# A change to a kernel

A Trainium2 kernel in raw Bass. Each change is traced through the code before it is run; then its result is given, and at the end why.

## The inputs

From the reference program:

~~~python
D_MODEL = 1024
BATCH = 1
SEQ = 512
DEPTH = 2
HEAD_DIM = 64
N_HEADS = D_MODEL // HEAD_DIM
N_KV_HEADS = 4
GRID_W = 64
NA_ROWS_MAX = 8
NA_COLS = 16
WINDOW = 128
BLOCK = 128
N_BUCKETS = 32
MAX_EXACT = 8
MAX_DISTANCE = 128
D_FF = 4 * D_MODEL
N_MIXERS = 2
N_A_LAYERS = (DEPTH + 1) // 2
N_B_LAYERS = DEPTH // 2
EPS = 1e-6
kernel_name = "hybrid_natten_swa_sqrelu_encoder"
_drawn_inputs = setup_inputs
def setup_inputs(seed: int = 0) -> dict:
    key = jax.random.key(seed)
    ks = jax.random.split(key, 14)
    f32 = jnp.float32
    D = D_MODEL
    kvd = N_KV_HEADS * HEAD_DIM
    res_scale = (2 * DEPTH) ** -0.5
    return {
        "x": jax.random.normal(ks[0], (BATCH, SEQ, D), f32),
        "mix_norm": 1.0 + 0.01 * jax.random.normal(ks[1], (DEPTH, D), f32),
        "mlp_norm": 1.0 + 0.01 * jax.random.normal(ks[2], (DEPTH, D), f32),
        "final_norm": 1.0 + 0.01 * jax.random.normal(ks[3], (D,), f32),
        "na_w_qkv": jax.random.normal(ks[4], (N_A_LAYERS, D, 3 * D), f32) * D ** -0.5,
        "na_rpb": 0.1 * jax.random.normal(ks[5], (N_A_LAYERS, N_HEADS, 2 * NA_ROWS_MAX - 1, 2 * NA_COLS - 1), f32),
        "na_w_o": jax.random.normal(ks[6], (N_A_LAYERS, D, D), f32) * D ** -0.5 * res_scale,
        "swa_w_qkv": jax.random.normal(ks[7], (N_B_LAYERS, D, D + 2 * kvd), f32) * D ** -0.5,
        "swa_sinks": 0.5 * jax.random.normal(ks[8], (N_B_LAYERS, N_HEADS), f32),
        "swa_w_o": jax.random.normal(ks[9], (N_B_LAYERS, D, D), f32) * D ** -0.5 * res_scale,
        "t5_rel_table": 0.1 * jax.random.normal(ks[10], (N_BUCKETS, N_HEADS), f32),
        "mlp_w_in": jax.random.normal(ks[11], (DEPTH, D, D_FF), f32) * D ** -0.5,
        "mlp_w_out": jax.random.normal(ks[12], (DEPTH, D_FF, D), f32) * D_FF ** -0.5 * res_scale,
    }
def setup_inputs(seed=0):
    import zlib
    import numpy as np
    out = dict(_drawn_inputs(seed))
    spreads = {}
    factors = {'mix_norm': 8.0,
     'mlp_norm': 6.749,
     'final_norm': 36.432,
     'na_rpb': 7.66,
     'swa_sinks': 8.0,
     't5_rel_table': 33.43}
    for name, (base, spread) in spreads.items():
        noise = np.random.default_rng([zlib.crc32(name.encode()), seed]).standard_normal(out[name].shape)
        drawn = base * np.exp(spread * noise) if base else spread * noise
        out[name] = __import__('jax').numpy.asarray(drawn.astype(out[name].dtype))
    for name, factor in factors.items():
        out[name] = (out[name] * factor).astype(out[name].dtype)
    return out
~~~

## The kernel

This version passes the check below. Parts that the changes do not touch are left out, as marked.

~~~python
import numpy as np
from contextlib import ExitStack
import concourse.bass as bass
from concourse import mybir
F32 = mybir.dt.float32
F32R = mybir.dt.float32r
ALU = mybir.AluOpType
ACT = mybir.ActivationFunctionType
P = 128
D, SEQ, FF = 1024, 512, 4096
HD, HEADS, KV = 64, 16, 4
ROWS, COLS = 8, 64
NA_COLS = 16
KT = D // P
PAIRS = HEADS // 2
QT = SEQ // P
BLOCKS = 8
CHUNK = BLOCKS * P
HALF = FF // 2 // P
EPS = 1e-6
LOWEST = -3.0e38
QC = COLS // QT
# ... lines 23 to 26 left out
RPB_R, RPB_C = 2 * ROWS - 1, 2 * NA_COLS - 1
PITCH = 64
BIAS_RUN = (ROWS - 1) * PITCH + BIASC
SW_FIRST = [0, 4, 1, 2, 3, 5]
SW_BLOCKS = [(0, 2), (0, 3), (1, 3), (2, 2)]
# ... lines 32 to 34 left out
UNIT = 6 * P
CH_NA, CH_NAO, CH_MLP0 = 0, 24, 32
CH_SW, CH_SWO, CH_MLP1 = 96, 108, 116
CHUNKS = 180
GR_NA, GR_NAO, GR_MLP0, GR_SW, GR_SWO, GR_MLP1 = 0, 24, 32, 80, 92, 100
# ... lines 40 to 45 left out
NA_EARLY = [(0, 8), (8, 14), (14, 20)]
SPLIT_AFTER = {0: 5, 2: 6, 4: 7, 6: 8, 7: 9}
UNITS_NA = 2 * PAIRS
TI_NA, TI_MLP0, TI_SW, TI_MLP1 = 0, 16, 48, 58
NORMS = 5
class At:
    def __init__(self, a, b=0, i=None):
        self.a, self.b, self.i = a, b, i
    def __add__(self, n):
        return At(self.a + n, self.b, self.i)
    def __mul__(self, n):
        return At(self.a * n, self.b * n, self.i)
    @property
    def v(self):
        return self.a if self.i is None or self.b == 0 else self.i * self.b + self.a
    @property
    def half(self):
        return At(self.a // 2, self.b // 2, self.i)
    @property
    def odd(self):
# ... lines 66 to 71 stand in the diff
            return ctx.enter_context(nc.sbuf_tensor(name, shape, dt))
        def sem(name):
            return ctx.enter_context(nc.semaphore(name))
# ... lines 75 to 78 left out
        u_hi, u_lo = sb("u_hi", [P, HALF, SEQ], F32R), sb("u_lo", [P, HALF, SEQ], F32R)
        k_hi, k_lo = sb("k_hi", [P, 2, SEQ], F32R), sb("k_lo", [P, 2, SEQ], F32R)
        v_parts = sb("v_parts", [P, 8, 2, 2, HD], F32R)
        v_quarters = v_parts[:].rearrange("p n h t d -> p n (h t) d")
        v_hi, v_lo = v_quarters[:, :, 0:4:3, :], v_quarters[:, :, 1:3, :]
        o_raw, o_tok = sb("o_raw", [P, 2, 2, HD]), sb("o_tok", [P, 2, 2, HD])
        pt_parts = sb("pt_parts", [P, 2, 8, P], F32R)
        pt_hi, pt_lo = pt_parts[:, 0, :, :], pt_parts[:, 1, :, :]
        bias = sb("bias_pairs", [P, 2, 2, ROWS * PITCH])
        probs = sb("probs", [P, 2 * UNIT])
        vT = sb("vT", [P, SEQ])
# ... lines 90 to 97 left out
        ident, ones = sb("ident", [P, P]), sb("ones", [P, P])
# ... lines 99 to 103 left out
        nmax, rsum = sb("nmax", [P, 2, QT]), sb("rsum", [P, 2, QT])
        esink, rden = sb("esink", [P, 2, QT]), sb("rden", [P, 2, 2, 2, 1])
# ... lines 106 to 108 left out
        acc = [ctx.enter_context(nc.psum_tensor(f"acc{n}", [P, SEQ], F32)) for n in range(2)]
        s_ps = ctx.enter_context(nc.psum_tensor("s_ps", [P, 2, 512], F32))
        pt_ps = ctx.enter_context(nc.psum_tensor("pt_ps", [P, 8, P], F32))
        om_ps = ctx.enter_context(nc.psum_tensor("om_ps", [P, 2, QT, P], F32))
        o_ps, misc_ps = om_ps[:, 0, :, :], om_ps[:, 1, :, :]
# ... lines 114 to 117 left out
        na_bias_landed = [sem("na_bias_landed0"), sem("na_bias_landed1")]
        t5_bias_landed = [sem("t5_bias_landed0"), sem("t5_bias_landed1")]
        y_stored, sinks_placed, rpb_reversed = sem("y_stored"), sem("sinks_placed"), sem("rpb_reversed")
        filled, pool_filled, ident_made = sem("filled"), sem("pool_filled"), sem("ident_made")
        t5_product, t5_cleared, t5_made = sem("t5_product"), sem("t5_cleared"), sem("t5_made")
        nsink_made = sem("nsink_made")
        w_hi_made, w_split, w_used = sem("w_hi_made"), sem("w_split"), sem("w_used")
        acc_taken = sem("acc_taken")
        early_done = sem("early_done")
        squared, tile_hi, tile_split = sem("squared"), sem("tile_hi"), sem("tile_split")
        x_prepared, h_split, sq_cleared = sem("x_prepared"), sem("h_split"), sem("sq_cleared")
        keys_doubled = sem("keys_doubled")
        idle_made, h_low, first_hi = sem("idle_made"), sem("h_low"), sem("first_hi")
        first_rstd_done, first_rstd_made = sem("first_rstd_done"), sem("first_rstd_made")
        stat_done, std_made, rstd_made = sem("stat_done"), sem("std_made"), sem("rstd_made")
# ... lines 133 to 139 stand in the diff
        first_logits, first_queries_hi = sem("first_logits"), sem("first_queries_hi")
        o_hi_made, o_split = sem("o_hi_made"), sem("o_split")
        y_made = sem("y_made")
        last_rstd_done = sem("last_rstd_done")
        half_tokens = [slice(0, SEQ // 2), slice(SEQ // 2, SEQ)]
# ... lines 145 to 149 left out
        def f32(ap):
            return ap.bitcast(F32)
# ... lines 152 to 161 left out
        def flat(t):
            return t.rearrange("p a b -> p (a b)")
        def rpb_rows(heads, r):
            first = rpb_dram[heads, 1 + PITCH * r:]
# ... lines 166 to 171 left out
        TOP, BOTTOM = slice(0, HD), slice(HD, P)
        na_probs = probs[:, 0:QT * ROWS * WC].rearrange("p (j n) -> p j n", j=QT)
        HEAD_ROWS = (TOP, BOTTOM)
# ... lines 175 to 180 left out
        def sw_probs(n, hh):
            blocks = SW_BLOCKS[n][1]
            at = (n % 2) * UNIT + blocks * P * hh
            return probs[:, at:at + blocks * P]
        def first_square(k):
            return probs[:, SEQ * (k % 3):SEQ * (k % 3 + 1)]
        def half_tiles(t, g):
# ... lines 188 to 193 stand in the diff
            return misc_ps if g else o_ps
        def sw_unit(p, n):
            return p * 4 + (UNITS_NA + n)
        block = ctx.enter_context(nc.Block())
        @block.sync
        def _(sp):
            def load_weights(c, place=None):
# ... lines 201 to 206 stand in the diff
            sp.dma_start(rpb_in[:], rpb).then_inc(rpb_landed, 16)
            load_weights(At(1))
            for k in range(2, KT):
                sp.dma_start(x[:, k, :], xT[k]).then_inc(x_landed[k], 16)
            load_weights(At(2))
            load_weights(At(3))
            with sp.Fori(2, CH_SW // 2) as i:
                for n in range(2):
# ... lines 215 to 221 stand in the diff
                sp.wait_ge(y_made, k + 1)
                sp.dma_start(out[k][:, half_tokens[0]], x[:, k, half_tokens[0]]).then_inc(y_stored, 16)
            for k in range(0, KT, 2):
                sp.wait_ge(y_made, KT + k + 2)
                sp.dma_start(out[k:k + 2, :, half_tokens[1]].rearrange("k p t -> p k t"),
                             x[:, k:k + 2, half_tokens[1]]).then_inc(y_stored, 16)
            sp.wait_ge(y_stored, 16 * (KT + KT // 2))
        @block.gpsimd
        def _(pool):
            nc.gpsimd.memset(rpb_pad[:], 0.0).then_inc(pool_filled, 1)
            nc.gpsimd.memset(ident[:], 0.0).then_inc(pool_filled, 1)
# ... lines 233 to 237 left out
            first = PITCH - NA_COLS - RPB_C
# ... lines 239 to 248 left out
            def masked_bias(pair, g):
# ... lines 250 to 253 left out
                for i in range(4):
                    rows, j = bias_rows(pair.odd, i // 2), 2 * g + i % 2
# ... lines 256 to 259 left out
            def split_weights(c):
                pool.wait_ge(w_hi_made, c + 1)
                pool.wait_ge(w_split, c)
                nc.gpsimd.tensor_tensor(w_lo[:, c % 2, :], w_raw[:, c % 2, :], f32(w_hi[:, c % 2, :]),
                                        ALU.subtract).then_inc(w_split, 1)
            def load_t5_bias(pair):
                heads = bass.ds((pair * 2).v, 2)
                for a in range(P // QC):
                    at = P - QC - QC * a
# ... lines 269 to 317 left out
        def _(pe):
# ... lines 319 to 326 left out
            def part(c, g, tile, ks, k0=0, first=True, last=True, taken=False, bank=None, weights=None):
                hi, lo = weights or (w_hi[:, c.odd, :], w_lo[:, c.odd, :])
                bank = acc[g.odd][:] if bank is None else bank
# ... lines 330 to 340 left out
            def early_part(ch, gr, heads_before, start, stop):
                heads = 0
                for n in range(start, stop):
                    (g, k), c, b = EARLY_BLOCKS[n], n // BLOCKS, slice(n % BLOCKS * P, (n % BLOCKS + 1) * P)
                    if n % BLOCKS == 0:
                        pe.wait_ge(w_split, ch + c + 1)
                    if k == 0 and g < 2:
                        pe.wait_ge(acc_taken, gr + g - 1)
                    if k == 0 and g == 2:
                        pe.wait_ge(logits_made, UNITS_NA + (4 * PAIRS if heads_before else 0))
                    if 2 * (k + 1) > heads:
                        heads = 2 * (k + 1)
                        pe.wait_ge(o_split, heads_before + heads)
                    bank = acc[g][:] if g < 2 else s_ps[:, g - 2, :]
                    odd = (ch + c) % 2
                    ins = product(bank, (w_hi[:, odd, b], w_lo[:, odd, b]), u_tile(k), k == 0, k == KT - 1)
                    if n % BLOCKS == BLOCKS - 1:
                        ins.then_inc(w_used, 1)
                    elif k == KT - 1:
                        ins.then_inc(early_done, 1)
# ... lines 361 to 397 left out
            def head_products(dst, queries, keys):
                parts = (((u_hi, k_hi), True, False), ((u_hi, k_lo), False, False), ((u_lo, k_hi), False, True))
# ... lines 400 to 414 left out
            def na_transpose(p, g):
                unit = p * 2 + g
                pe.wait_ge(probs_made, (unit + 1).v)
                if unit.a >= 1:
                    pe.wait_ge(pt_split, unit.v)
                for j in range(QT):
                    for b in range(2):
# ... lines 422 to 445 stand in the diff
                unit = p * 2 + g
                pe.wait_ge(pt_split, (unit + 1).v)
                pe.wait_ge(v_split, (p * 2 + 2).v)
# ... lines 449 to 456 left out
                ins.then_inc(pv_done, 1)
# ... lines 458 to 466 left out
            def na_step(m, dense=True):
                p, c, g = m + -1, m * 3 + CH_NA, m * 3 + GR_NA
                def dense_part(n, first=0, last=KT):
                    if dense:
                        part(c + n, g + n, h_tile, ALL[first:last])
                    else:
                        start, stop = NA_EARLY[n]
                        early_part(CH_NAO, GR_NAO, 0, start + first, min(start + last, stop))
# ... lines 475 to 481 left out
                na_scores(p, 1)
                dense_part(1)
                na_values(p, 0)
# ... lines 485 to 495 stand in the diff
                                     stop=True).then_inc(t5_product, 1)
                early_part(ch, gr, heads_before, LAST_OUT, len(EARLY_BLOCKS))
                for n in range(2):
                    pe.wait_ge(acc_taken, gr + n + 1)
                    part(At(ch + EARLY + n), At(gr + EARLY + n), u_tile, ALL, taken=True)
                for n in range(2, 4):
                    part(At(ch + EARLY + n), At(gr + EARLY + n), u_tile, ALL)
            def last_group(split):
                pe.wait_ge(tile_split, split + HALF)
                for n, t in enumerate(half_tokens):
                    pe.wait_ge(acc_taken, LAST_G + n - 1)
                    bank = acc[1 - n][:, t]
                    for c in range(2):
                        if n == 0:
                            pe.wait_ge(w_split, CHUNKS - 1 + c)
# ... lines 511 to 565 left out
            def sw_scores(p, n):
                if n == 0:
                    first = p.a == 0 and p.b == 0
                    pe.wait_ge(tile_split, TI_SW + 2 if first else (p + (TI_SW + 3)).v)
                    pe.wait_ge(keys_doubled, 2 if first else 4)
                pe.wait_ge(logits_made, sw_unit(p, n).v)
                kb, nb = SW_BLOCKS[n]
                for hh in range(2):
                    queries, keys = q_stack(p.odd, hh)[:, P * n:P * (n + 1)], slice(P * kb, P * (kb + nb))
                    nc.tensor.matmul(s_ps[:, hh, 0:nb * P], queries, k_stack_hi(p.odd, hh)[:, keys], start=True, stop=False)
                    ins = nc.tensor.matmul(s_ps[:, hh, 0:nb * P], queries, k_stack_lo(p.odd, hh)[:, keys], start=False,
                                           stop=True)
                ins.then_inc(scores_done, 1)
            def sw_transpose(p, n):
# ... lines 580 to 600 stand in the diff
                    pe.wait_ge(v_split, UNITS_NA + 1)
                transpose_v([vT[:, b * P:(b + 1) * P] for b in range(QT)])
            def sw_step(m, before=True, last=None):
                p, c, g = m + -1, m + (CH_SW + 4), m + (GR_SW + 4)
                def dense_part(n):
                    if last == 8:
                        early_part(CH_SWO, GR_SWO, HEADS, n + 4, n + 5)
                    elif n < 4:
                        part(c, g, h_tile, [4 + n])
                    elif last == 7:
                        early_part(CH_SWO, GR_SWO, HEADS, n - 4, n - 3)
                    else:
                        part(c + 1, g + 1, h_tile, [n - 4])
# ... lines 614 to 629 stand in the diff
            pe.wait_ge(ident_made, 1)
            first_groups()
            na_step(At(1))
            with pe.Fori(0, 3) as i:
# ... lines 634 to 640 stand in the diff
            part(At(CH_SW + 2), At(GR_SW + 2), h_tile, ALL)
            part(At(CH_SW + 3), At(GR_SW + 3), h_tile, range(4))
            sw_v_blocks(0)
            part(At(CH_SW + 3), At(GR_SW + 3), h_tile, range(4, 8))
# ... lines 645 to 649 left out
            pe.wait_ge(v_split, UNITS_NA + 2)
            sw_step(At(1), before=False)
            with pe.Fori(0, 2) as i:
                for n in range(2):
                    sw_step(At(2 + n, 2, i))
            sw_step(At(6))
# ... lines 656 to 666 stand in the diff
            def split_weights(c):
                if c.a >= 2:
                    act.wait_ge(w_used, (c + -1).v)
                act.wait_ge(w_landed[c.odd], ((c.half + 1) * 16).v)
                nc.scalar.copy(w_hi[:, c.odd, :], w_raw[:, c.odd, :]).then_inc(w_hi_made, 1)
# ... lines 672 to 681 left out
            def gain_of(n, k):
                at = k + KT * n
# ... lines 684 to 704 left out
            def tile_high(g, e, dst, square=None, order=None):
# ... lines 706 to 710 left out
                if order is not None:
                    dst, src = order[0](dst), order[1](src)
                nc.scalar.copy(dst, src).then_inc(tile_hi, 1)
            def queries_high(m):
                first = m.a == 0 and m.b == 0
                act.wait_ge(acc_taken, GR_SW + 2 if first else (m + (GR_SW + 5)).v)
                src = scaled[:, 1 if first else m.odd, :]
                nc.scalar.copy(q_stack(m.odd, 0)[TOP, :], src[TOP, :]).then_inc(first_queries_hi, 1)
                nc.scalar.copy(q_stack(m.odd, 1)[BOTTOM, :], src[BOTTOM, :]).then_inc(tile_hi, 1)
# ... lines 720 to 726 left out
            def v_high(batch, dst):
                act.wait_ge(vt_done, (batch + 1).v)
                nc.scalar.copy(dst, misc_ps[:].rearrange("p n (h d) -> p n h d", h=2)).then_inc(v_hi_made, 1)
# ... lines 730 to 732 left out
            def pt_high(unit, blocks):
                act.wait_ge(pt_done, (unit + 1).v)
                nc.scalar.copy(pt_hi[:, 0:blocks, :], pt_ps[:, 0:blocks, :]).then_inc(pt_hi_made, 1)
# ... lines 736 to 787 left out
            def output_projection(ch, gr, norm):
                split_weights(At(ch + EARLY))
                for k in range(KT):
                    prepare_x(norm, At(k), lambda: act.wait_ge(acc_taken, gr + k + 1))
                    if k in SPLIT_AFTER:
                        split_weights(At(ch + SPLIT_AFTER[k]))
                load_sqrt()
# ... lines 795 to 841 left out
            def sw_exp(p, n, hh):
# ... lines 843 to 845 left out
                else:
                    act.wait_ge(logits_made, (sw_unit(p, n) + 1).v)
# ... lines 848 to 850 left out
            def sw_sinks(p, g):
                if g == 0:
                    act.wait_ge(sinks_placed, (p + 1).v)
                for hh in range(2):
                    s = slice(2 * hh, 2 * hh + 2)
# ... lines 856 to 882 stand in the diff
            split_weights(At(0))
            act.wait_ge(gain_landed, 16)
            for k in range(KT):
# ... lines 886 to 902 left out
            deviation(2)
            split_weights(At(CH_SW + 2))
            keys_high(0)
# ... lines 906 to 916 stand in the diff
                    sw_step(At(2 + n, 2, i))
            sw_step(At(8), dense=False)
            sw_pt_high(At(7), 3)
            sw_o_high(At(7), 0)
# ... lines 921 to 925 left out
        def _(dve):
            def split_weights(c):
                dve.wait_ge(w_hi_made, (c + 1).v)
                nc.vector.tensor_tensor(w_lo[:, c.odd, :], w_raw[:, c.odd, :], f32(w_hi[:, c.odd, :]),
                                        ALU.subtract).then_inc(w_split, 1)
            def clear_squares(n):
                nc.vector.memset(sqsum[:], 0.0).then_inc(sq_cleared, 1)
            def finish_x(n, k):
# ... lines 934 to 942 left out
                nc.vector.tensor_tensor(sqsum[:], sqsum[:], probs[:, SEQ * k.odd:SEQ * (k.odd + 1)],
                                        ALU.add).then_inc(h_split, 1)
            def reciprocal_deviation(n):
                dve.wait_ge(std_made, n + 1)
                nc.vector.reciprocal(rstd[:], rstd[:]).then_inc(rstd_made, 1)
                dve.wait_ge(rstd_made, n + 1)
            def scale(c, g, dst, factor, op=ALU.mult, order=lambda t: t, bank=None):
                bank = acc[g.odd][:] if bank is None else bank
                dve.wait_ge(w_used, (c + 1).v)
                nc.vector.scalar_tensor_tensor(out=dst, in0=order(bank), scalar=factor,
                                               in1=order(rstd[:]), op0=op, op1=ALU.mult).then_inc(acc_taken, 1)
            def scale_tile(c, g, e, factor, op=ALU.mult):
                if e.a >= 2:
                    dve.wait_ge(tile_split, (e + -1).v)
                scale(c, g, scaled[:, e.odd, :], factor, op)
            def tile_low(e, dst, hi, order=(lambda t: t, lambda t: t)):
# ... lines 959 to 982 stand in the diff
                nc.vector.reciprocal(dens_of(rden, g), rsum[:, g, :]).then_inc(den_made, 1)
            def na_o_sum(p, g):
                unit = p * 2 + g
                dve.wait_ge(pv_done, (unit + 1).v)
                dve.wait_ge(o_shifted, (unit + 1).v)
                if unit.a >= 1:
                    dve.wait_ge(o_split, unit.v)
                nc.vector.tensor_tensor(o_t[TOP, :, :], om_ps[TOP, :, 0, :], o_far[TOP, :, :], ALU.add)
                nc.vector.tensor_tensor(o_t[BOTTOM, :, :], om_ps[BOTTOM, :, 3, :], o_far[BOTTOM, :, :],
                                        ALU.add).then_inc(o_added, 1)
                dve.wait_ge(o_added, (unit + 1).v)
                nc.vector.tensor_tensor(o_t[TOP, :, :], om_ps[TOP, :, 1, :], o_t[TOP, :, :], ALU.add)
                nc.vector.tensor_tensor(o_t[BOTTOM, :, :], om_ps[BOTTOM, :, 2, :], o_t[BOTTOM, :, :],
                                        ALU.add).then_inc(o_summed, 1)
# ... lines 997 to 1028 left out
            def first_tiles():
# ... lines 1030 to 1032 left out
                nc.vector.reciprocal(first_std[:], first_std[:]).then_inc(rstd_made, 1)
# ... lines 1034 to 1040 left out
            def na_step(m, dense=True, before=True):
                p, c, g = m + -1, m * 3 + CH_NA, m * 3 + GR_NA
                na_logits(p, 0)
                if not before:
                    split_weights(c + 1)
                else:
                    na_o_sum(p + -1, 1)
# ... lines 1048 to 1060 stand in the diff
                    tile_low(e, u_lo[:, 8 + m.odd, :], u_hi[:, 8 + m.odd, :], (in_tiles, by_tile))
                    e = m * 2 + (TI_NA + 1)
                    scale_tile(c + 1, g + 1, e, 1.0)
                    split_weights(c + 3)
# ... lines 1065 to 1076 left out
            def add_early(ch, done_before, k):
# ... lines 1078 to 1081 left out
                bank = acc[k][:] if k < 2 else s_ps[:, k - 2, :]
                nc.vector.tensor_tensor(x[:, k, :], bank, x[:, k, :], ALU.add).then_inc(acc_taken, 1)
            def output_projection(ch, gr, norm):
                def add(k):
                    if k < EARLY:
                        add_early(ch, 0 if norm == 1 else EARLY - 1, k)
                    else:
                        add_to_x(At(ch + k), At(gr + k), At(k))
                split_weights(At(ch + EARLY))
                add(0)
                for k in range(KT):
                    if k < EARLY - 1:
                        add(k + 1)
                    elif k >= EARLY:
                        add(k)
                    finish_x(norm, At(k))
                    if k in SPLIT_AFTER:
                        split_weights(At(ch + SPLIT_AFTER[k]))
            def last_norm():
                def add(n):
# ... lines 1102 to 1105 left out
                def reciprocal(n):
                    dve.wait_ge(std_made, NORMS + n)
                    nc.vector.reciprocal(last_std[:, n, :], last_std[:, n, :]).then_inc(rstd_made, 1)
                    dve.wait_ge(last_rstd_done, n + 1)
# ... lines 1110 to 1164 left out
            def sw_logits(p, n):
                unit = sw_unit(p, n)
                dve.wait_ge(scores_done, (unit + 1).v)
                if n == 0:
                    dve.wait_ge(t5_bias_landed[p.odd], ((p.half + 1) * (16 * P // QC)).v)
                    dve.wait_ge(sinks_placed, (p + 1).v)
                dve.wait_ge(pt_done, (unit + -1).v)
                dve.sem_inc(logits_begun, 1)
                kb, nb = SW_BLOCKS[n]
                at = (kb - n + 1) * P
                for hh in range(2):
                    ins = logits(sw_probs(n, hh), s_ps[:, hh, 0:nb * P], bias[:, p.odd, hh, at:at + nb * P], sw_nsink[:, p.odd, hh:hh + 1],
                                 n // 2, 2 * hh + n % 2)
# ... lines 1178 to 1199 stand in the diff
                scale_tile(m + (CH_SW + 4), m + (GR_SW + 4), m + (TI_SW + 2), HD ** -0.5)
            def queries_low(m):
                first = m.a == 0 and m.b == 0
                src = scaled[:, 1 if first else m.odd, :]
                for hh in range(2):
                    if hh == 0:
                        dve.wait_ge(first_queries_hi, (m + 1).v)
                    else:
                        dve.wait_ge(tile_hi, TI_SW + 2 if first else (m + (TI_SW + 3)).v)
                    own, other = HEAD_ROWS[hh], HEAD_ROWS[1 - hh]
                    ins = nc.vector.tensor_tensor(q_stack(m.odd, hh)[other, :], src[own, :],
                                                  f32(q_stack(m.odd, hh)[own, :]), ALU.subtract)
                ins.then_inc(tile_split, 1)
            def keys_low(kv):
                dve.wait_ge(tile_hi, TI_SW + 2 * kv + 1)
                for hh in range(2):
                    own = HEAD_ROWS[hh]
                    ins = nc.vector.tensor_tensor(k_stack_lo(kv, hh)[own, :], scaled[own, 0, :],
                                                  f32(k_stack_hi(kv, hh)[own, :]), ALU.subtract)
                ins.then_inc(tile_split, 1)
# ... lines 1220 to 1243 stand in the diff
            nc.vector.memset(eps[:], EPS).then_inc(filled, 1)
            dve.wait_ge(filled, 1)
            nc.vector.tensor_copy(idle_a[:], ones[:]).then_inc(idle_made, 1)
            nc.vector.tensor_copy(idle_b[:].rearrange("p (a b) -> p a b", a=QT),
                                  ones[:, None, :].to_broadcast([P, QT, P])).then_inc(idle_made, 1)
# ... lines 1249 to 1270 left out
            nc.vector.tensor_scalar(nsink[:], sink[:], -1.0, None, ALU.mult).then_inc(nsink_made, 1)
# ... lines 1272 to 1274 left out
            nc.vector.tensor_copy(t5_row[:, P - 1:P - 1 + RELS], flat(misc_ps[:])[0:HEADS, 0:RELS]).then_inc(t5_made, 1)
# ... lines 1276 to 1282 left out
            scale_first_queries()
            split_weights(At(CH_SW + 3))
            queries_low(At(0))
# ... lines 1286 to 1308 stand in the diff
            mlp(CH_MLP1, GR_MLP1, TI_MLP1, 3)
def blocks_of(w):
    k, m = w.shape
    t = w.reshape(k // P, P, m // P, P).transpose(2, 0, 1, 3).reshape(-1, BLOCKS, P, P)
# ... lines 1313 to 1339 left out
def kernel(x, mix_norm, mlp_norm, final_norm, na_w_qkv, na_rpb, na_w_o, swa_w_qkv, swa_sinks, swa_w_o,
# ... lines 1341 to 1348 left out
    sw_k, sw_v = sw[:, D:D + KV * HD], sw[:, D + KV * HD:]
    sw_kv = np.concatenate([sw_k[:, :P], sw_v[:, :P], sw_k[:, P:], sw_v[:, P:]], axis=1)
    sw_o = arr(swa_w_o)[0].reshape(HEADS, HD, D)[heads].reshape(D, D)
# ... lines 1352 to 1380 left out
~~~

## The check

Each version is built for the chip and then run in the instruction-level simulator with its race detector on. The run must end, and the outputs must be finite and agree with the reference within bounds. A version can fail by a data race, a semaphore race, a deadlock, NaN or inf, wrong values, a read of memory that it has not written, or a refusal by the build. The simulator fills memory that was never written with NaN and refuses most reads of bytes that still belong to an earlier tile.

## Change 1, to the kernel above

~~~diff
--- before.py
+++ after.py
@@ -66,6 +66,7 @@
         return self.a % 2
 def encoder(nc, xT, wstream, gains, rpb, sinks, rel_table, na_mask, onehot, out):
     t5_dram = nc.dram_tensor("t5_shifted", (QC, HEADS, T5_W), F32, kind="Internal").ap()
+    rden_dram = nc.dram_tensor("inverse_sums", (2, QT, P), F32, kind="Internal").ap()
     rpb_dram = nc.dram_tensor("rpb_reversed", (HEADS, RPB_R * PITCH), F32, kind="Internal").ap()
     with ExitStack() as ctx:
         def sb(name, shape, dt=F32):
@@ -133,7 +134,8 @@
         bias_made, logits_begun = sem("bias_made"), sem("logits_begun")
         scores_done, logits_made, probs_made = sem("scores_done"), sem("logits_made"), sem("probs_made")
         pt_done, pt_hi_made, pt_split, pv_done = sem("pt_done"), sem("pt_hi_made"), sem("pt_split"), sem("pv_done")
-        o_added, o_summed, ot_done, esink_made = sem("o_added"), sem("o_summed"), sem("ot_done"), sem("esink_made")
+        o_added, o_summed, esink_made = sem("o_added"), sem("o_summed"), sem("esink_made")
+        rden_stored, rden_landed = sem("rden_stored"), sem("rden_landed")
         vt_done, v_hi_made, v_split = sem("vt_done"), sem("v_hi_made"), sem("v_split")
         den_made, exp_made, na_first_logits = sem("den_made"), sem("exp_made"), sem("na_first_logits")
         o_shifted = sem("o_shifted")
@@ -188,6 +190,17 @@
             return by_tile(t)[:, 2 * g:2 * g + 2, :, :]
         def half_blocks(t, hh):
             return t[:, 256 * hh:256 * (hh + 1)]
+        sw_v = v_parts[:].rearrange("p n h t d -> p n (h t d)").rearrange("p n (t h d) -> p n t h d", t=2, h=2)
+        sw_v_hi, sw_v_lo = sw_v[:, :, 0, :, :], sw_v[:, :, 1, :, :]
+        sw_pt = u_lo[:, 10:16, :].rearrange("p a b -> p (a b)").rearrange("p (t b h u q) -> p t b h u q", t=2, b=3, h=2, u=2)
+        sw_rden = vT[:].rearrange("p (g n) -> p g n", g=2)
+        sw_o = o_tok[:].rearrange("p h j d -> p (h j d)")
+        def dens_of(t, g):
+            return t[:, g, :, :, :].rearrange("p a b c -> p (a b c)")
+        def sw_pt_part(t, n):
+            first, blocks = SW_BLOCKS[n]
+            first -= n // 2
+            return sw_pt[:, t, first:first + blocks, :, n % 2, :].rearrange("p b h q -> p (b h) q")
         def sw_unit_by(p, n, by):
             return p + (n + by) // 4, (n + by) % 4
         def sw_bank(g):
@@ -201,6 +214,20 @@
                 if c.a >= 2 or c.b:
                     sp.wait_ge(w_split, (c + -1).v)
                 sp.dma_start(w_raw[:, c.odd, :], wstream[c.v if place is None else place]).then_inc(w_landed[c.odd], 16)
+            def turn_inverse(p, g):
+                sp.wait_ge(den_made, (p * 4 + (HEADS + 2 * g + 2)).v)
+                if p.a >= 1:
+                    sp.wait_ge(o_summed, (p * 2 + (HEADS - 1 + g)).v)
+                sp.dma_start(rden_dram[g].rearrange("t q -> q t"), dens_of(rden, g), allow_slow_non_contiguous=True).then_inc(rden_stored, 16)
+                sp.wait_ge(rden_stored, (p * 32 + 16 * (g + 1)).v)
+                for hh in range(2):
+                    sp.dma_start(sw_rden[HEAD_ROWS[hh], g, :], rden_dram[g, 2 * hh:2 * hh + 2, :].rearrange("t q -> (t q)").partition_broadcast(HD)
+                                 ).then_inc(rden_landed, 16)
+            def sw_step(m, before=True):
+                if before:
+                    turn_inverse(m + -2, 1)
+                load_weights(m + (CH_SW + 7))
+                turn_inverse(m + -1, 0)
             load_weights(At(0))
             for k in range(2):
                 sp.dma_start(x[:, k, :], xT[k]).then_inc(x_landed[k], 16)
@@ -215,7 +242,12 @@
                     load_weights(At(n, 2, i))
             for n, place in enumerate(SW_FIRST):
                 load_weights(At(CH_SW + n), CH_SW + place)
-            with sp.Fori((CH_SW + len(SW_FIRST)) // 2, CHUNKS // 2) as i:
+            for n in range(6, 8):
+                load_weights(At(CH_SW + n))
+            for m in range(1, PAIRS + 1):
+                sw_step(At(m), before=m > 1)
+            turn_inverse(At(7), 1)
+            with sp.Fori((CH_SWO + 4) // 2, CHUNKS // 2) as i:
                 for n in range(2):
                     load_weights(At(n, 2, i))
             for k in range(KT):
@@ -422,24 +454,6 @@
                         ins = nc.tensor.transpose(pt_ps[:, 2 * j + b, :], na_probs[:, j, b * P:(b + 1) * P],
                                                   ident[:])
                 ins.then_inc(pt_done, 1)
-            def values(dst, tiles, v_blocks, hh):
-                last = len(tiles) - 1
-                for b, (t, n) in enumerate(zip(tiles, v_blocks)):
-                    def low():
-                        nc.tensor.matmul(dst[:, HD * hh:HD * (hh + 1)], pt_lo[:, t, :], v_hi[:, n, hh, :], start=False,
-                                         stop=False)
-                    if b:
-                        low()
-                    ins = nc.tensor.matmul(dst, pt_hi[:, t, :], v_parts[:, n, hh, :, :].rearrange("p a b -> p (a b)"),
-                                           start=b == 0, stop=b == last)
-                    if not b:
-                        low()
-                return ins
-            def transpose_o(done, bank):
-                pe.wait_ge(o_summed, (done + 1).v)
-                for jj in range(2):
-                    ins = nc.tensor.transpose(bank[:, jj, :], o_tok[:, jj, :, :].rearrange("p a b -> p (a b)"), ident[:])
-                ins.then_inc(ot_done, 1)
             def outputs_read(units):
                 pe.wait_ge(o_summed, units.v)
             def na_values(p, g):
@@ -485,11 +499,9 @@
                 na_transpose(p, 1)
                 dense_part(2)
                 na_values(p, 1)
-            def output_projection(ch, gr, heads_before, start, bank):
+            def output_projection(ch, gr, heads_before, start, with_table):
                 early_part(ch, gr, heads_before, start, LAST_OUT)
-                if bank is not None:
-                    transpose_o(At(heads_before + HEADS - 1), bank)
-                else:
+                if with_table:
                     pe.wait_ge(table_landed, 16 * 2)
                     outputs_read(At(UNITS_NA))
                     nc.tensor.matmul(flat(misc_ps[:])[0:HEADS, 0:RELS], table[:], onehot_sb[:], start=True,
@@ -580,21 +592,25 @@
                 unit = sw_unit(p, n)
                 pe.wait_ge(probs_made, (unit + 1).v)
                 pe.wait_ge(pt_split, unit.v)
-                at = 0
-                for hh in range(2):
-                    for b in range(SW_BLOCKS[n][1]):
-                        ins = nc.tensor.transpose(pt_ps[:, at, :], sw_probs(n, hh)[:, b * P:(b + 1) * P], ident[:])
-                        at += 1
+                for b in range(SW_BLOCKS[n][1]):
+                    for hh in range(2):
+                        ins = nc.tensor.transpose(pt_ps[:, 2 * b + hh, :], sw_probs(n, hh)[:, b * P:(b + 1) * P], ident[:])
                 ins.then_inc(pt_done, 1)
-            def sw_values(p, n):
-                kb, nb = SW_BLOCKS[n]
-                pe.wait_ge(pt_split, (sw_unit(p, n) + 1).v)
-                if n % 2 == 0:
-                    pe.wait_ge(o_split, (p * 2 + (HEADS - 1 + n // 2)).v)
-                for hh in range(2):
-                    ins = values(sw_bank(n // 2)[:, 2 * hh + n % 2, :], range(nb * hh, nb * hh + nb),
-                                 range(4 * p.odd + kb, 4 * p.odd + kb + nb), hh)
-                ins.then_inc(pv_done, 1)
+            def sw_values(p, g):
+                pe.wait_ge(pt_split, (sw_unit(p, 2 * g + 1) + 1).v)
+                pe.wait_ge(o_summed, (p * 2 + (HEADS - 1 + g)).v)
+                dst = flat(sw_bank(g)).rearrange("p (h u q) -> p h u q", h=2, u=2)
+                def products(b, units, start=False, stop=False):
+                    block = 4 * p.odd + g + b
+                    stationary = [t[:, block, :, :].rearrange("p h d -> p (h d)") for t in (sw_v_hi, sw_v_lo)]
+                    for n, (v, t) in enumerate(((0, 0), (0, 1), (1, 0))):
+                        ins = nc.tensor.matmul(dst[:, :, units, :], stationary[v], sw_pt[:, t, b, :, units, :],
+                                               start=start and n == 0, stop=stop and n == 2)
+                    return ins
+                both, only = ((0, 1), 2) if g == 0 else ((1, 2), 0)
+                products(both[0], slice(0, 2), start=True)
+                products(only, slice(1 - g, 2 - g))
+                products(both[1], slice(0, 2), stop=True).then_inc(pv_done, 2)
             def sw_v_blocks(kv):
                 pe.wait_ge(acc_taken, GR_SW + 2 * kv + 3)
                 if kv:
@@ -614,16 +630,14 @@
                 for n in range(4):
                     if before or n >= 1:
                         sw_transpose(*sw_unit_by(p, n, -1))
-                    if n == 0 and before:
-                        transpose_o(p * 2 + (HEADS - 2), sw_bank(0))
-                    if n == 2 and before:
-                        transpose_o(p * 2 + (HEADS - 1), sw_bank(1))
                     dense_part(2 * n)
-                    dense_part(2 * n + 1)
                     if n < 3 or last != 8:
                         sw_scores(*sw_unit_by(p, n, 1))
-                    if before or n >= 1:
-                        sw_values(*sw_unit_by(p, n, -1))
+                    dense_part(2 * n + 1)
+                    if n == 0 and before:
+                        sw_values(p + -1, 1)
+                    if n == 2:
+                        sw_values(p, 0)
             pe.wait_ge(idle_made, 2)
             keep_busy(12)
             pe.wait_ge(filled, 1)
@@ -634,7 +648,7 @@
                 for n in range(2):
                     na_step(At(2 + n, 2, i))
             na_step(At(8), dense=False)
-            output_projection(CH_NAO, GR_NAO, 0, NA_EARLY[-1][1], None)
+            output_projection(CH_NAO, GR_NAO, 0, NA_EARLY[-1][1], True)
             mlp(CH_MLP0, GR_MLP0, TI_MLP0, 1)
             part_after_norm(At(CH_SW), At(GR_SW), 2)
             part(At(CH_SW + 1), At(GR_SW + 1), h_tile, ALL)
@@ -656,11 +670,9 @@
             sw_step(At(7), last=7)
             sw_step(At(8), last=8)
             sw_transpose(At(7), 3)
-            early_part(CH_SWO, GR_SWO, HEADS, 12, 14)
-            transpose_o(At(2 * HEADS - 2), sw_bank(0))
-            early_part(CH_SWO, GR_SWO, HEADS, 14, 16)
-            sw_values(At(7), 3)
-            output_projection(CH_SWO, GR_SWO, HEADS, 2 * BLOCKS, sw_bank(1))
+            early_part(CH_SWO, GR_SWO, HEADS, 12, 16)
+            sw_values(At(7), 1)
+            output_projection(CH_SWO, GR_SWO, HEADS, 2 * BLOCKS, False)
             mlp(CH_MLP1, GR_MLP1, TI_MLP1, 3)
         @block.scalar
         def _(act):
@@ -856,27 +868,29 @@
                     ins = nc.scalar.activation(esink[:, g, s], nmax[:, g, s], ACT.Exp, bias=sw_sink[:, p.odd, hh:hh + 1])
                 ins.then_inc(esink_made, 1)
             def sw_pt_high(p, n):
-                pt_high(sw_unit(p, n), 2 * SW_BLOCKS[n][1])
+                act.wait_ge(pt_done, (sw_unit(p, n) + 1).v)
+                nc.scalar.copy(sw_pt_part(0, n), pt_ps[:, 0:2 * SW_BLOCKS[n][1], :]).then_inc(pt_hi_made, 1)
             def sw_o_high(p, g):
-                act.wait_ge(ot_done, (p * 2 + (g + 1)).v)
-                nc.scalar.copy(half_blocks(u_hi[:, p.v, :], g), flat(sw_bank(g)[:, 0:2, :])).then_inc(o_hi_made, 1)
+                act.wait_ge(o_summed, (p * 2 + (HEADS + g + 1)).v)
+                nc.scalar.copy(half_blocks(u_hi[:, p.v, :], g), sw_o).then_inc(o_hi_made, 1)
             def sw_step(m, before=True, dense=True):
                 p = m + -1
                 for n in range(4):
                     if before or n >= 1:
                         sw_pt_high(*sw_unit_by(p, n, -1))
+                    if n == 0 and before:
+                        sw_o_high(p + -1, 0)
+                    if n == 2 and dense:
+                        queries_high(m)
                     sw_exp(p, n, 0)
                     sw_exp(p, n, 1)
-                    if n % 2 == 1:
-                        sw_sinks(p, n // 2)
-                    if n == 0 and before:
-                        sw_o_high(p + -1, 0)
+                    if n == 1:
+                        sw_sinks(p, 0)
                     if n == 2 and before:
                         sw_o_high(p + -1, 1)
-                    if n == 2 and dense:
-                        queries_high(m)
                     if n == 3:
                         split_weights(m + (CH_SW + 6))
+                        sw_sinks(p, 1)
             act.dma_start(gain[:], gains).then_inc(gain_landed, 16)
             act.wait_ge(filled, 2)
             load_sqrt()
@@ -906,11 +920,11 @@
             split_weights(At(CH_SW + 3))
             queries_high(At(0))
             split_weights(At(CH_SW + 4))
-            v_high(At(UNITS_NA), v_hi[:, 0:4, :, :])
+            v_high(At(UNITS_NA), sw_v_hi[:, 0:4, :, :])
             split_weights(At(CH_SW + 5))
             keys_high(1)
             split_weights(At(CH_SW + 6))
-            v_high(At(UNITS_NA + 1), v_hi[:, 4:8, :, :])
+            v_high(At(UNITS_NA + 1), sw_v_hi[:, 4:8, :, :])
             sw_step(At(1), before=False)
             with act.Fori(0, 3) as i:
                 for n in range(2):
@@ -959,24 +973,14 @@
                 dve.wait_ge(tile_hi, (e + 1).v)
                 nc.vector.tensor_tensor(order[0](dst), order[1](scaled[:, e.odd, :]), order[0](f32(hi)),
                                         ALU.subtract).then_inc(tile_split, 1)
-            def v_low(batch, s):
+            def v_low(batch, hi, lo):
                 dve.wait_ge(v_hi_made, (batch + 1).v)
-                nc.vector.tensor_tensor(v_lo[:, s, :, :], misc_ps[:].rearrange("p n (h d) -> p n h d", h=2),
-                                        f32(v_hi[:, s, :, :]), ALU.subtract).then_inc(v_split, 1)
+                nc.vector.tensor_tensor(lo, misc_ps[:].rearrange("p n (h d) -> p n h d", h=2), f32(hi),
+                                        ALU.subtract).then_inc(v_split, 1)
             def pt_low(unit, blocks):
                 dve.wait_ge(pt_hi_made, (unit + 1).v)
                 nc.vector.tensor_tensor(pt_lo[:, 0:blocks, :], pt_ps[:, 0:blocks, :], f32(pt_hi[:, 0:blocks, :]),
                                         ALU.subtract).then_inc(pt_split, 1)
-            def o_sum(done, unit, g, bank, dens):
-                dve.wait_ge(pv_done, (unit + 1).v)
-                parts = bank[:].rearrange("p i (t d) -> p i d t", t=2)
-                dens(g)
-                nc.vector.tensor_reduce(o_raw[:].rearrange("p h j d -> p (h j) d"), parts, mybir.AxisListType.X, ALU.add).then_inc(o_added, 1)
-                dve.wait_ge(o_added, (done + 1).v)
-                nc.vector.tensor_tensor(o_tok[:].rearrange("p j h d -> p h j d"), o_raw[:],
-                                        rden[:, g, :, :, :].to_broadcast([P, 2, 2, HD]), ALU.mult).then_inc(o_summed, 1)
-            def dens_of(t, g):
-                return t[:, g, :, :, :].rearrange("p a b c -> p (a b c)")
             def na_inverse(p, g):
                 unit = p * 2 + g
                 dve.wait_ge(exp_made, (unit + 1).v)
@@ -1048,13 +1052,13 @@
                 na_inverse(p, 0)
                 if before:
                     na_o_low(p + -1, 1)
-                v_low(p * 2, slice(0, 4))
+                v_low(p * 2, v_hi[:, 0:4, :, :], v_lo[:, 0:4, :, :])
                 if dense:
                     e = m * 2 + TI_NA
                     scale_tile(c, g, e, HD ** -0.5)
                 na_logits(p, 1)
                 pt_low(p * 2, 8)
-                v_low(p * 2 + 1, slice(4, 8))
+                v_low(p * 2 + 1, v_hi[:, 4:8, :, :], v_lo[:, 4:8, :, :])
                 na_inverse(p, 1)
                 if dense:
                     split_weights(c + 2)
@@ -1178,22 +1182,29 @@
                     if hh == 0:
                         ins.then_inc(first_logits, 1)
                 ins.then_inc(logits_made, 1)
-            def sw_o_sum(p, g):
-                done = p * 2 + (HEADS + g)
-                def dens(g):
-                    dve.wait_ge(esink_made, (p * 2 + (g + 1)).v)
-                    nc.vector.tensor_tensor(dens_of(rden, g), rsum[:, g, :], esink[:, g, :], ALU.add).then_inc(den_made, 1)
-                    made = p * 4 + (HEADS + 2 * g)
-                    dve.wait_ge(den_made, (made + 1).v)
-                    nc.vector.reciprocal(dens_of(rden, g), dens_of(rden, g)).then_inc(den_made, 1)
-                    dve.wait_ge(den_made, (made + 2).v)
-                o_sum(done, sw_unit(p, 2 * g + 1), g, sw_bank(g), dens)
+            def sw_inverse(p, g):
+                made = p * 4 + (HEADS + 2 * g)
+                dve.wait_ge(esink_made, (p * 2 + (g + 1)).v)
+                nc.vector.tensor_tensor(dens_of(rden, g), rsum[:, g, :], esink[:, g, :], ALU.add).then_inc(den_made, 1)
+                dve.wait_ge(den_made, (made + 1).v)
+                nc.vector.reciprocal(dens_of(rden, g), dens_of(rden, g)).then_inc(den_made, 1)
             def sw_pt_low(p, n):
-                pt_low(sw_unit(p, n), 2 * SW_BLOCKS[n][1])
+                dve.wait_ge(pt_hi_made, (sw_unit(p, n) + 1).v)
+                nc.vector.tensor_tensor(sw_pt_part(1, n), pt_ps[:, 0:2 * SW_BLOCKS[n][1], :], f32(sw_pt_part(0, n)),
+                                        ALU.subtract).then_inc(pt_split, 1)
+            def sw_normalise(p, g):
+                dve.wait_ge(pv_done, (sw_unit(p, 2 * g + 1) + 1).v)
+                dve.wait_ge(rden_landed, (p * 64 + 32 * (g + 1)).v)
+                dve.wait_ge(o_split, (p * 2 + (HEADS + g)).v)
+                bank = flat(sw_bank(g)).rearrange("p (h n) -> p h n", h=2)
+                for hh in range(2):
+                    rows = HEAD_ROWS[hh]
+                    ins = nc.vector.tensor_tensor(sw_o[rows, :], bank[rows, hh, :], sw_rden[rows, g, :], ALU.mult)
+                ins.then_inc(o_summed, 1)
             def sw_o_low(p, g):
                 dve.wait_ge(o_hi_made, (p * 2 + (HEADS + g + 1)).v)
-                nc.vector.tensor_tensor(half_blocks(u_lo[:, p.v, :], g), flat(sw_bank(g)[:, 0:2, :]),
-                                        half_blocks(f32(u_hi[:, p.v, :]), g), ALU.subtract).then_inc(o_split, 1)
+                nc.vector.tensor_tensor(half_blocks(u_lo[:, p.v, :], g), sw_o, half_blocks(f32(u_hi[:, p.v, :]), g),
+                                        ALU.subtract).then_inc(o_split, 1)
             def scale_first_queries():
                 scale_tile(At(CH_SW + 1), At(GR_SW + 1), At(TI_SW + 1), HD ** -0.5)
             def scale_queries(m):
@@ -1220,24 +1231,28 @@
             def sw_step(m, before=True, dense=True):
                 p = m + -1
                 for n in range(4):
+                    if n == 0 and before:
+                        sw_normalise(p + -1, 0)
                     if before or n >= 1:
                         sw_pt_low(*sw_unit_by(p, n, -1))
+                    if n < 3 or dense:
+                        sw_logits(*sw_unit_by(p, n, 1))
+                    if n == 0 and before:
+                        sw_inverse(p + -1, 1)
                     if n == 0:
                         split_weights(m + (CH_SW + 5))
-                    if n == 1 and before:
-                        sw_o_sum(p + -1, 1)
-                    if n == 3:
-                        sw_o_sum(p, 0)
-                    if n < 3 or dense:
-                        sw_logits(*sw_unit_by(p, n, 1))
                     if n == 0 and before:
                         sw_o_low(p + -1, 0)
                     if n == 1 and dense:
                         scale_queries(m)
+                    if n == 1:
+                        sw_inverse(p, 0)
+                    if n == 2 and before:
+                        sw_normalise(p + -1, 1)
+                    if n == 2 and dense:
+                        queries_low(m)
                     if n == 2 and before:
                         sw_o_low(p + -1, 1)
-                    if n == 2 and dense:
-                        queries_low(m)
                     if n == 3 and not dense:
                         split_weights(m + (CH_SW + 6))
             nc.vector.memset(ones[:], 1.0).then_inc(filled, 1)
@@ -1286,23 +1301,25 @@
             dve.wait_ge(t5_stored, 16 * QC)
             scale(At(CH_SW + 2), At(GR_SW + 2), vT[:, :], 1.0)
             split_weights(At(CH_SW + 4))
-            v_low(At(UNITS_NA), slice(0, 4))
+            v_low(At(UNITS_NA), sw_v_hi[:, 0:4, :, :], sw_v_lo[:, 0:4, :, :])
             scale_tile(At(CH_SW + 3), At(GR_SW + 3), At(TI_SW + 2), 1.0)
             split_weights(At(CH_SW + 5))
             keys_low(1)
             dve.wait_ge(vt_done, UNITS_NA + 1)
             scale(At(CH_SW + 4), At(GR_SW + 4), vT[:, :], 1.0)
             sw_logits(At(0), 0)
-            v_low(At(UNITS_NA + 1), slice(4, 8))
+            v_low(At(UNITS_NA + 1), sw_v_hi[:, 4:8, :, :], sw_v_lo[:, 4:8, :, :])
             sw_step(At(1), before=False)
             with dve.Fori(0, 3) as i:
                 for n in range(2):
                     sw_step(At(2 + n, 2, i))
             sw_step(At(8), dense=False)
             sw_pt_low(At(7), 3)
+            sw_inverse(At(7), 1)
+            sw_normalise(At(7), 0)
+            split_weights(At(CH_SWO + 3))
             sw_o_low(At(7), 0)
-            split_weights(At(CH_SWO + 3))
-            sw_o_sum(At(7), 1)
+            sw_normalise(At(7), 1)
             clear_squares(3)
             sw_o_low(At(7), 1)
             output_projection(CH_SWO, GR_SWO, 3)
~~~

### Trace

Step 1. The hunks, in order.
- New DRAM `rden_dram` (2, 4, 128).
- Semaphore `ot_done` goes; `rden_stored` and `rden_landed` come, one of each.
- Views: `sw_v` over `v_parts`, `sw_pt` over `u_lo[:, 10:16]`, `sw_rden` over `vT`, `sw_o` over `o_tok`.
- Sync: `turn_inverse` stores `rden[g]` to DRAM and broadcasts it to `sw_rden`; the loads of chunks 102 to 111 are interleaved with it.
- PE: `values` and `transpose_o` removed; `sw_transpose` block order is now 2b+hh; `sw_values` runs per half and writes transposed output; `sw_step` and the tail are reordered.
- Scalar: `sw_pt_high`, `sw_o_high` and the step order.
- Vector: `sw_inverse`, `sw_pt_low`, `sw_normalise`, `sw_o_low`, the step order and the tail.

Step 2. Shapes of the views. `u_lo[:, 10:16]` holds 6·512 = 3072 elements, and t·b·h·u·q = 2·3·2·2·128 = 3072. `sw_pt_part` merges b (step 512) with h (step 256, count 2), which is one uniform step. `vT` gives 2·256, and the broadcast source `rden_dram[g, 2*hh:2*hh+2, :]` is 256 long. `o_tok` gives 256. All agree.

Step 3. Does `sw_values` form the right sum? For g=0, units 0 and 1 use `SW_BLOCKS` (0,2) and (0,3): blocks 0 and 1 for both units, block 2 for unit 1. The code has `both=(0,1)`, `only=2`, `slice(1,2)`. For g=1 the blocks are (1,3) and (2,2): blocks 1,2,3 for unit 2 and 2,3 for unit 3. With `block = 4*odd+g+b`, b=1,2 serve both and b=0 serves `slice(0,1)`. The first matmul covers all 512 columns of one bank with start set, so later ones add. `sw_normalise` takes rows of head hh from `bank[rows, hh, :]`, the matching head. Correct.

Step 4. Can `sw_pt` be overwritten before PE reads it? Unit 2 rewrites the u=0 slots that `sw_values(p,0)` read. PE issues `sw_values(p,0)` at the end of n=2 and `sw_transpose(p,2)` at n=3; Scalar waits `pt_done` of unit (p,2). The Trainium skill's TensorE page says MATMULs start and complete in program order, so that read is over. Likewise `sw_values(p,1)` at n=0 precedes the transpose of (p+1,0) at n=1.

Step 5. `o_tok` reuse. `sw_normalise(p,g)` waits `o_split >= 2p+16+g`, which means every earlier `sw_o_low` has finished, and those follow Scalar's read through `o_hi_made`. On Vector, `sw_o_low(p-1,0)` (n=0) precedes `sw_normalise(p-1,1)` (n=2), so no self-deadlock. `o_summed` is 16 after the first layer, then 16+2p+g+1 after normalise (p,g); `sw_o_high` waits exactly that. `pv_done` rises by 2 per half, so 16+4p+2g+2 is met.

Step 6. Are the first writers of `sw_rden` clear of the old `vT`? Vector's `v_low(UNITS_NA+1)` waits `v_hi_made`, which follows `vt_done` of the second transpose. It comes before `sw_inverse(0,0)`, whose `den_made` gates the store. That is ordered.

Step 7. Does sync starve the weights? Chunks 96 to 101 load first, then 102 and 103, then 104 to 111 in steps 1 to 8; the loop resumes at 112. In step 8, `turn_inverse(6,1)` needs `den_made` from Vector step 8, n=0, issued before that step's `split_weights(109)`. Chunk 111 waits `w_split >= 110`, the split of 109. No cycle there.

Step 8. Buffers of the inverse trip. `turn_inverse(p,g)` waits `o_summed >= 2p+15+g`, which is normalise (p-1,g) done, so the old `rden_dram[g]` and `sw_rden[g]` have been consumed, provided that normalise's own wait was sound.

Step 9. Can a wait on `rden_landed` be met by the wrong increments? Each turn issues two DMAs of 16. `sw_normalise(p,g)` waits `p*64 + 32*(g+1)`: (0,0) at 32, (0,1) at 64, (1,0) at 96, the last two at 480 and 512. Sync never waits on `rden_landed`; after issuing a turn's two broadcasts it goes on. So the next turn's broadcasts need another order after these landings.

Turn (0,1) after (0,0): Vector step 2, n=0 runs `sw_normalise(0,0)`, waiting 32, and only then `sw_inverse(0,1)`. The `den_made` of (0,1), 16+2+2 = 20, therefore follows the landing. This pair is ordered.

Turn (1,0) after (0,1): in the same step n=1 runs `sw_inverse(1,0)` and n=2 runs `sw_normalise(0,1)`. So `den_made >= 22` can hold before the wait at 64. The other gate is `o_summed >= 2+15 = 17`, which is normalise (0,0), not (0,1). Between the turns sync runs `load_weights`, waiting only `w_split`, and its own `rden_stored`, which count stores, not broadcasts. Nothing orders the broadcasts of (1,0) after those of (0,1).

Step 10. What the counter then permits. Before turn (0,1) lands it is 32. The wait at 64 can be reached by one broadcast of (0,1) and one of (1,0), for example with the lower half's row of (0,1) still in flight. The DMA page of the Trainium skill says DMAs on one issuing queue are not completed FIFO, and that two in flight must not share a semaphore for such a wait. The same holds for every middle trip, p to p+1.

Step 11. The tail repeats it for the other half: `sw_inverse(At(7),1)` stands before `sw_normalise(At(7),0)`. Turn (7,1) needs `den_made >= 28+16+4 = 48` and `o_summed >= 14+15+1 = 30`, which is normalise (6,1). Neither includes the wait at 480, so (7,1)'s broadcasts can share in meeting it.

Step 12. Is `rden_stored` the same fault? Sync waits each 16 itself before the next store: 16, 32, 48. Only one store is ever outstanding, so this closes.

Step 13. Weighing. The arithmetic, banks and most handshakes hold. The fault is the single `rden_landed` over two halves, with turn (p+1,0) unordered against the landing of (p,1). It is structural and first met at the wait for 64. A data race on `sw_rden` is only its consequence, since the wait proves nothing about which broadcast landed. The forecast is a semaphore race.

Verdict before the run: it fails with a semaphore race (chance of passing: 9 in 100).

### Result

The version passed the check. It also gave the right result on a Trainium2 chip.

## Why change 1 passed

A near version failed with a data race:

~~~text
RaceCondition: Single-core race (core 0)
WRITE(o_tok) without proper synchronization with prior op READ(o_tok) which is DVE instruction #617, but this WRITE is only synchronized with DVE instructions through #616.
Prior Instruction I-5927 : DVE TensorTensor out=[dt.float32r@u_lo_set:R[DVE_tmp_5934][[8192, 128], [1, 256]]] in=[dt.float32@o_tok_set:[[256, 128], [1, 256]], dt.float32@u_hi_set:R[DVE_tmp_5932][[8192, 128], [1, 256]]] op=AluOpType.subtract  update:S[o_split]++1
[cut]
~~~

From that version to this one:

~~~diff
--- before.py
+++ after.py
@@ -1196,4 +1196,5 @@
                 dve.wait_ge(pv_done, (sw_unit(p, 2 * g + 1) + 1).v)
                 dve.wait_ge(rden_landed, (p * 64 + 32 * (g + 1)).v)
+                dve.wait_ge(o_split, (p * 2 + (HEADS + g)).v)
                 bank = flat(sw_bank(g)).rearrange("p (h n) -> p h n", h=2)
                 for hh in range(2):
~~~

The easiest break was `sw_o`, one buffer over `o_tok` that serves both halves of every pair, as `o_tok` did before, but now with readers on Scalar and Vector in place of PE's transposes. Vector's `sw_normalise` writes it, Scalar and Vector's `sw_o_low` read it. The line that keeps it right is `dve.wait_ge(o_split, (p * 2 + (HEADS + g)).v)`: `o_split` is 16 after the first layer and rises once per `sw_o_low`, so 16 + 2p + g means all earlier ones are complete. The near version lacks only this line. Its message names the subtract into `u_lo` reading `o_tok` (I-5927, with `update:S[o_split]++1`) as DVE #617, while the new write is synchronized only through #616. The writer is not named; in the second layer only `sw_normalise` writes `o_tok`. The rule that program order on Vector does not suffice comes from the message.

The shared `rden_landed` also holds. Before a turn's broadcasts, Sync waits on `rden_stored` for its own store. By the DMA page, a semaphore increment lands after every earlier write of its SDMA engine. The store is 128 by 4 on both sides, so by the page's rule for k it likely uses all 16 engines. The previous broadcasts have then landed. No run isolates this.

The trace in hindsight. Step 9 went wrong: "Nothing orders the broadcasts of (1,0) after those of (0,1)." It dismissed `rden_stored` because it counts stores, not broadcasts, without asking what a store's completion implies. The printed `sp.wait_ge(rden_stored, (p * 32 + 16 * (g + 1)).v)` stands between the store of (1,0) and its broadcasts. It waits for 48, so all 16 increments of that store. The DMA page makes each increment a strongly ordered write behind every earlier write of that engine, across queues, and the store's outer dim of 128 gives k = 16.

Step 10 cited the no-FIFO warning, whose example is a later DMA on one engine; it does not fit a waited store on all 16. By that rule the broadcasts of two turns are never in flight together, so the mixed count of 64 that step 10 describes does not occur. Step 11 falls by the same line, since the store of (7,1) follows the broadcasts of (7,0). Step 13 called the fault structural on that basis. The passing version does not have it by that rule. Step 5 did close the near version's race correctly. Step 1 has a small slip: chunks 102 and 103 load before the first turn, as step 7 says, and only 104 to 111 load in the steps with the turns.

To carry over. When two DMA turns of one queue share a landing semaphore, check whether a fully waited DMA of that same queue on all 16 engines stands between them before calling the count ambiguous. When one buffer serves both halves of a pipeline and its readers change, check that each rewrite waits for the last read, on the same engine too.
